# Start-up of the first layer: input load order, halved first weight chunks, and the order of the first norm's squares

A Trainium2 kernel in raw Bass, reviewed for correctness before it was run.

## The reference

~~~python
import jax, jax.numpy as jnp
from jax import lax
import numpy as np
D_MODEL = 1024
BATCH = 1
SEQ = 512
DEPTH = 2
DEC_BATCH = 1
DEC_SEQ = 32
PAST_LEN = 1024
CHUNK = 64
Q_BLOCK = 128
D_PLE = 256
SB_HEADS = 8
SB_HEAD_DIM = 64
MLA_HEADS = 8
MLA_NOPE = 64
MLA_ROPE = 32
MLA_V = 64
KV_LORA = 128
D_FF = 2816
CONV_W = 3
ROPE_THETA = 10000.0
EPS = 1e-6
SB_W = SB_HEADS * SB_HEAD_DIM
MLA_QW = MLA_HEADS * (MLA_NOPE + MLA_ROPE)
MLA_OW = MLA_HEADS * MLA_V
IN_COLS = 3 * SB_W + MLA_QW + KV_LORA + MLA_ROPE + 2 * D_MODEL
SPLIT_POINTS = (SB_W, 2 * SB_W, 3 * SB_W, 3 * SB_W + MLA_QW, 3 * SB_W + MLA_QW + KV_LORA,
                3 * SB_W + MLA_QW + KV_LORA + MLA_ROPE, 3 * SB_W + MLA_QW + KV_LORA + MLA_ROPE + D_MODEL)
SB_SCALE = SB_HEAD_DIM ** -0.5
MLA_SCALE = (MLA_NOPE + MLA_ROPE) ** -0.5
kernel_name = 'stickbreak_mla_convffn_stream_step'
def rmsnorm(x, g):
    xf = x.astype(jnp.float32)
    y = xf * lax.rsqrt(jnp.mean(xf * xf, axis=-1, keepdims=True) + EPS)
    return (y * g.astype(jnp.float32)).astype(x.dtype)
def rope(x, pos):
    half = x.shape[-1] // 2
    freqs = jnp.power(ROPE_THETA, -jnp.arange(half, dtype=jnp.float32) / half)
    ang = pos.astype(jnp.float32)[:, None] * freqs[None, :]
    shape = (1, pos.shape[0]) + (1,) * (x.ndim - 3) + (half,)
    cos, sin = jnp.cos(ang).reshape(shape), jnp.sin(ang).reshape(shape)
    xf = x.astype(jnp.float32)
    x1, x2 = xf[..., :half], xf[..., half:]
    return jnp.concatenate([x1 * cos - x2 * sin, x1 * sin + x2 * cos], axis=-1).astype(x.dtype)
def sb_attend(q, k, v, q_pos, k_pos):
    z = jnp.einsum('bqhd,bkhd->bhqk', q, k).astype(jnp.float32) * SB_SCALE
    visible = k_pos[None, :] < q_pos[:, None]
    log_1mb = jnp.where(visible, jax.nn.log_sigmoid(-z), 0.0)
    suffix = lax.cumsum(log_1mb, axis=3, reverse=True) - log_1mb
    a = jnp.where(visible, jnp.exp(jax.nn.log_sigmoid(z) + suffix), 0.0)
    return jnp.einsum('bhqk,bkhd->bqhd', a.astype(v.dtype), v)
def mla_attend(q_lat, q_rope, c_kv, k_rope, q_pos, k_pos):
    s = (jnp.einsum('bqhl,bkl->bhqk', q_lat, c_kv).astype(jnp.float32)
         + jnp.einsum('bqhr,bkr->bhqk', q_rope, k_rope).astype(jnp.float32)) * MLA_SCALE
    visible = (k_pos[None, :] // CHUNK) <= (q_pos[:, None] // CHUNK)
    p = jax.nn.softmax(jnp.where(visible, s, -jnp.inf), axis=-1)
    return jnp.einsum('bhqk,bkl->bqhl', p.astype(c_kv.dtype), c_kv)
def sweep_query_blocks(fn, qs, q_pos):
    B, S = qs[0].shape[:2]
    nb = S // Q_BLOCK
    def to_blocks(a):
        return jnp.moveaxis(a.reshape((B, nb, Q_BLOCK) + a.shape[2:]), 1, 0)
    out = lax.map(lambda args: fn(args[0], args[1]),
                  (tuple(to_blocks(a) for a in qs), q_pos.reshape(nb, Q_BLOCK)))
    out = jnp.moveaxis(out, 0, 1)
    return out.reshape((B, S) + out.shape[3:])
def trunk_layer(x, p, pos, past, lw):
    (w_in, ckv_gain, w_uk, w_uv, w_proj_sb, w_proj_mla, w_out, g_pre_mix, g_post_mix,
     g_pre_ffn, g_post_ffn, w_up, conv_w, conv_b, w_down, w_ple_gate, w_ple_proj) = lw
    B, T, _ = x.shape
    h = rmsnorm(x, g_pre_mix)
    q_sb, k_sb, v_sb, q_mla, ckv, k_rope, gate_a, gate_b = jnp.split(h @ w_in, SPLIT_POINTS, axis=-1)
    q_sb = q_sb.reshape(B, T, SB_HEADS, SB_HEAD_DIM)
    k_sb = k_sb.reshape(B, T, SB_HEADS, SB_HEAD_DIM)
    v_sb = v_sb.reshape(B, T, SB_HEADS, SB_HEAD_DIM)
    q_mla = q_mla.reshape(B, T, MLA_HEADS, MLA_NOPE + MLA_ROPE)
    q_nope, q_rope = q_mla[..., :MLA_NOPE], rope(q_mla[..., MLA_NOPE:], pos)
    ckv = rmsnorm(ckv, ckv_gain)
    k_rope = rope(k_rope, pos)
    q_lat = jnp.einsum('bthn,lhn->bthl', q_nope, w_uk)
    if past is None:
        k_pos = pos
        conv_past = jnp.zeros((B, CONV_W - 1, 2 * D_FF), x.dtype)
        o_sb = sweep_query_blocks(lambda qs, qp: sb_attend(qs[0], k_sb, v_sb, qp, k_pos), (q_sb,), pos)
        o_lat = sweep_query_blocks(lambda qs, qp: mla_attend(qs[0], qs[1], ckv, k_rope, qp, k_pos),
                                   (q_lat, q_rope), pos)
    else:
        pk, pv, pc, pr, conv_past = past
        k_all = jnp.concatenate([pk, k_sb], axis=1)
        v_all = jnp.concatenate([pv, v_sb], axis=1)
        c_all = jnp.concatenate([pc, ckv], axis=1)
        r_all = jnp.concatenate([pr, k_rope], axis=1)
        k_pos = jnp.arange(pk.shape[1] + T, dtype=jnp.int32)
        o_sb = sb_attend(q_sb, k_all, v_all, pos, k_pos)
        o_lat = mla_attend(q_lat, q_rope, c_all, r_all, pos, k_pos)
    o_mla = jnp.einsum('bthl,lhv->bthv', o_lat, w_uv)
    y_a = o_sb.reshape(B, T, SB_W) @ w_proj_sb
    y_b = o_mla.reshape(B, T, MLA_OW) @ w_proj_mla
    mix = (jax.nn.sigmoid(gate_a) * y_a + jax.nn.sigmoid(gate_b) * y_b) @ w_out
    x = x + rmsnorm(mix, g_post_mix)
    u = rmsnorm(x, g_pre_ffn) @ w_up
    u_ext = jnp.concatenate([conv_past, u], axis=1)
    uc = conv_b
    for i in range(CONV_W):
        uc = uc + u_ext[:, i:i + T] * conv_w[i]
    gate, val = uc[..., :D_FF], uc[..., D_FF:]
    f = (jax.nn.gelu(gate, approximate=True) * val) @ w_down
    x = x + rmsnorm(f, g_post_ffn)
    x = x + jax.nn.sigmoid(x @ w_ple_gate) * (p @ w_ple_proj)
    new_conv = u_ext[:, -(CONV_W - 1):]
    return x, (k_sb, v_sb, ckv, k_rope, new_conv)
def setup_inputs(seed: int = 0) -> dict:
    key = jax.random.key(seed)
    ks = jax.random.split(key, 32)
    def nrm(k, shape, scale=1.0):
        return jax.random.normal(k, shape, jnp.float32) * scale
    def gain(k, n):
        return 1.0 + 0.01 * jax.random.normal(k, (DEPTH, n), jnp.float32)
    return {
        'x_prompt': nrm(ks[0], (BATCH, SEQ, D_MODEL)),
        'x_sample': nrm(ks[1], (DEC_BATCH, DEC_SEQ, D_MODEL)),
        'p_prompt': nrm(ks[2], (DEPTH, BATCH, SEQ, D_PLE)),
        'p_sample': nrm(ks[3], (DEPTH, DEC_BATCH, DEC_SEQ, D_PLE)),
        'cache_sb_k': nrm(ks[4], (DEPTH, DEC_BATCH, PAST_LEN, SB_HEADS, SB_HEAD_DIM)),
        'cache_sb_v': nrm(ks[5], (DEPTH, DEC_BATCH, PAST_LEN, SB_HEADS, SB_HEAD_DIM)),
        'cache_mla_ckv': nrm(ks[6], (DEPTH, DEC_BATCH, PAST_LEN, KV_LORA)),
        'cache_mla_krope': nrm(ks[7], (DEPTH, DEC_BATCH, PAST_LEN, MLA_ROPE)),
        'state_ffn_conv': nrm(ks[8], (DEPTH, DEC_BATCH, CONV_W - 1, 2 * D_FF)),
        'w_in': nrm(ks[9], (DEPTH, D_MODEL, IN_COLS), D_MODEL ** -0.5),
        'ckv_gain': gain(ks[10], KV_LORA),
        'w_uk': nrm(ks[11], (DEPTH, KV_LORA, MLA_HEADS, MLA_NOPE), KV_LORA ** -0.5),
        'w_uv': nrm(ks[12], (DEPTH, KV_LORA, MLA_HEADS, MLA_V), KV_LORA ** -0.5),
        'w_proj_sb': nrm(ks[13], (DEPTH, SB_W, D_MODEL), SB_W ** -0.5),
        'w_proj_mla': nrm(ks[14], (DEPTH, MLA_OW, D_MODEL), MLA_OW ** -0.5),
        'w_out': nrm(ks[15], (DEPTH, D_MODEL, D_MODEL), D_MODEL ** -0.5),
        'g_pre_mix': gain(ks[16], D_MODEL),
        'g_post_mix': gain(ks[17], D_MODEL),
        'g_pre_ffn': gain(ks[18], D_MODEL),
        'g_post_ffn': gain(ks[19], D_MODEL),
        'w_up': nrm(ks[20], (DEPTH, D_MODEL, 2 * D_FF), D_MODEL ** -0.5),
        'conv_w': nrm(ks[21], (DEPTH, CONV_W, 2 * D_FF), CONV_W ** -0.5),
        'conv_b': nrm(ks[22], (DEPTH, 2 * D_FF), 0.01),
        'w_down': nrm(ks[23], (DEPTH, D_FF, D_MODEL), D_FF ** -0.5),
        'w_ple_gate': nrm(ks[24], (DEPTH, D_MODEL, D_MODEL), D_MODEL ** -0.5),
        'w_ple_proj': nrm(ks[25], (DEPTH, D_PLE, D_MODEL), D_PLE ** -0.5),
    }
def reference(x_prompt, x_sample, p_prompt, p_sample, cache_sb_k, cache_sb_v, cache_mla_ckv,
              cache_mla_krope, state_ffn_conv, w_in, ckv_gain, w_uk, w_uv, w_proj_sb, w_proj_mla,
              w_out, g_pre_mix, g_post_mix, g_pre_ffn, g_post_ffn, w_up, conv_w, conv_b, w_down,
              w_ple_gate, w_ple_proj):
    T_p = x_prompt.shape[1]
    T_s = x_sample.shape[1]
    past_len = cache_sb_k.shape[2]
    pos_p = jnp.arange(T_p, dtype=jnp.int32)
    pos_s = past_len + jnp.arange(T_s, dtype=jnp.int32)
    xp, xs = x_prompt, x_sample
    st_p, st_s = [], []
    for i in range(DEPTH):
        lw = (w_in[i], ckv_gain[i], w_uk[i], w_uv[i], w_proj_sb[i], w_proj_mla[i], w_out[i],
              g_pre_mix[i], g_post_mix[i], g_pre_ffn[i], g_post_ffn[i], w_up[i], conv_w[i],
              conv_b[i], w_down[i], w_ple_gate[i], w_ple_proj[i])
        xp, sp = trunk_layer(xp, p_prompt[i], pos_p, None, lw)
        past = (cache_sb_k[i], cache_sb_v[i], cache_mla_ckv[i], cache_mla_krope[i], state_ffn_conv[i])
        xs, ss = trunk_layer(xs, p_sample[i], pos_s, past, lw)
        st_p.append(sp)
        st_s.append(ss)
    sbk_p = jnp.stack([s[0] for s in st_p])
    sbv_p = jnp.stack([s[1] for s in st_p])
    ckv_p = jnp.stack([s[2] for s in st_p])
    kr_p = jnp.stack([s[3] for s in st_p])
    conv_p = jnp.stack([s[4] for s in st_p])
    sbk_s = jnp.stack([s[0] for s in st_s])
    sbv_s = jnp.stack([s[1] for s in st_s])
    ckv_s = jnp.stack([s[2] for s in st_s])
    kr_s = jnp.stack([s[3] for s in st_s])
    conv_s = jnp.stack([s[4] for s in st_s])
    return (xp, xs, sbk_p, sbv_p, ckv_p, kr_p, conv_p, sbk_s, sbv_s, ckv_s, kr_s, conv_s)
_drawn_inputs = setup_inputs
def setup_inputs(seed=0):
    import zlib
    import numpy as np
    out = dict(_drawn_inputs(seed))
    spreads = {}
    factors = {'ckv_gain': 5.378,
     'g_pre_mix': 4.326,
     'g_post_mix': 5.427,
     'g_pre_ffn': 4.95,
     'g_post_ffn': 7.569,
     'conv_b': 5.256,
     'cache_mla_ckv': 3.387,
     'cache_mla_krope': 3.044}
    for name, (base, spread) in spreads.items():
        noise = np.random.default_rng([zlib.crc32(name.encode()), seed]).standard_normal(out[name].shape)
        drawn = base * np.exp(spread * noise) if base else spread * noise
        out[name] = __import__('jax').numpy.asarray(drawn.astype(out[name].dtype))
    for name, factor in factors.items():
        out[name] = (out[name] * factor).astype(out[name].dtype)
    return out
~~~

## The kernel before

This version passed the check below.

Parts that the change does not touch are left out, as marked.

~~~python
from contextlib import ExitStack
import concourse.bass as bass
import numpy as np
from concourse import mybir
F32 = mybir.dt.float32
F32R = mybir.dt.float32r
BF16 = mybir.dt.bfloat16
ALU = mybir.AluOpType
ACT = mybir.ActivationFunctionType
P = 128
DEPTH = 2
D = 1024
KT = D // P
SEQ, DEC, PAST = 512, 32, 1024
T = SEQ + DEC
HT = T // 2
QB = SEQ // P
CB = PAST // P
TAIL = T - P
SH, SD = 8, 64
MH, NOPE, ROPE, MV, LORA = 8, 64, 32, 64, 128
CHUNK = 64
DFF = 2816
FT = DFF // P
PLE = 256
EPS = 1e-6
SB_SCALE = SD ** -0.5
MLA_SCALE = (NOPE + ROPE) ** -0.5
NEG = -1e30
PAIRS = SH // 2
CW = KT * P
FFN_PARTS = [8, 8, 6]
SLOTS = 4
RW = 24448
CHUNKS = [("v", i) for i in range(4)] + [("c", 0), ("kr", 0), ("ukuv", 0)]
# ... lines 36 to 42 left out
FFN = _up(0) + _up(1) + _down(0) + _up(2) + _down(1) + _down(2)
CHUNKS += FFN + [(n, j) for j in range(KT) for n in ("pleg", "plep")]
CHUNK_AT = {c: n for n, c in enumerate(CHUNKS)}
STREAM = [("c", 0), ("kr", 0), ("q", 0), ("k", 0), ("v", 0), ("v", 1), ("q", 1), ("k", 1), ("ukuv", 0), ("qr", 0),
# ... lines 47 to 50 left out
MIXES = [("yb", 0), ("yb", 1), ("ga", 4), ("gb", 4), ("ya", 2), ("yb", 2), ("ga", 5), ("gb", 5), ("ya", 3), ("yb", 3),
# ... lines 52 to 56 left out
ST_AT = {c: n for n, c in enumerate(STREAM)}
CACHES = [c for c in STREAM if c[0] in ("K", "V", "CC")]
NST = len(STREAM)
LOADS = [sum(KT // 2 if STREAM[m % NST][0] in ("v", "pp") else 1 for m in range(n % SLOTS, n + 1, SLOTS))
# ... lines 61 to 69 left out
V_GPM, V_GQM, V_GPF, V_GQF = 0, KT, 2 * KT, 3 * KT
V_CW = 4 * KT
V_CB = V_CW + 3 * 2 * FT
V_CG = V_CB + 2 * FT
V_ST = V_CG + 1
NV = V_ST + 2 * 2 * FT + 1
C_ONES, C_ID = 0, P
C_TRI, C_NEG1 = 2 * P, 3 * P
C_MD, C_MM, C_MT, C_MS = 4 * P, 5 * P, 6 * P, 7 * P
NCONST = 9 * P
def _q_swap(n=32):
    return [(i + n // 2) % n for i in range(n)]
def build(nc, x_in, p_in, wstream, vec, kc, vc, cct, cc, krc, consts, trig,
          y_out, k_out, v_out, c_out, kr_out, conv_out):
    top = ExitStack()
    with top:
        def sb(name, shape, dt=F32, stack=top):
            return stack.enter_context(nc.sbuf_tensor(name, shape, dt))
        ps = top.enter_context(nc.psum_tensor("ps", [P, 8, 512], F32))
# ... lines 89 to 99 left out
        with ExitStack() as shared:
            R = sb("R", [P, RW], F32R, shared)
        RF = sb("RF", [P, RW])
        with ExitStack() as shared:
            Ar = sb("Ar", [P, KT * T], F32R, shared)
        A = sb("A", [P, KT * T])
# ... lines 106 to 133 left out
        ATW = 10 * P
# ... lines 135 to 161 left out
        SW = PAST + DEC
# ... lines 163 to 183 left out
        ZB = 4
# ... lines 185 to 193 left out
            return ap.rearrange("p (r c) -> p r c", r=2)
        def at_view(x, qb):
            o = qb * (qb + 1) // 2 * P
            return at[:, x, :, o:o + P * (qb + 1)]
        def backward(ap, n):
            return ap[:, n - 1::-1]
        late = RF[:, 0:4 * P]
        start_sq = [A[:, j * T:(j + 1) * T] for j in range(KT)]
        R_POS, R_NEG, R_MLA, R_MAX = range(4)
        XL = KT // 4
        units = [("s", t, qb) for t in (0, 1) for qb in range(QB)] + [("S", 0, 0)]
        units += [("s", t, qb) for t in (2, 3) for qb in range(QB)] + [("S", 1, 0)]
        NS = len(units)
        units += [("m", t, qb) for t in range(PAIRS) for qb in range(QB)] + [("M", 0, 0), ("M", 1, 0)]
        NU = len(units)
        STEPS = NU + 1
        def start(br, t):
            return units.index((br, t, 0))
        def spread(tiles, quotas):
# ... lines 213 to 218 left out
        FILL = spread([("v", 1), ("q", 1), ("k", 1), ("qr", 0), ("v", 2), ("q", 2), ("k", 2), ("qr", 1), ("v", 3), ("q", 3), ("k", 3),
# ... lines 220 to 223 left out
        AFTER = {0: [("vt", 0)], 1: [("ct", 0)], 2: [("vt", 1)], 6: [("vt", 2)], 11: [("vt", 3)], 13: [("ukt", 0)], 14: [("ot", 0)],
                 15: [("kv", 0)], 20: [("kv", 1)], 21: [("ot", 1)], 22: [("ql", 0)], 24: [("kv", 2)], 26: [("ql", 1)],
                 28: [("kv", 3)], 30: [("ql", 2)], 32: [("ql", 3)]}
        AHEAD = {start(br, t) + d: [("pv" + h + br, t)] for br in "sm" for t in range(PAIRS) for h, d in (("a", 3), ("b", 5))}
# ... lines 228 to 238 left out
        EVENTS = []
# ... lines 240 to 275 left out
        UPPER = {("nm", 1): (6, 7), ("nm", 2): (4, 5), ("nm", 3): (6, 7), ("nm", 0): (6, 7), ("upg", 1): (6, 7),
                 ("pleg", 2): (4, 5), ("pleg", KT - 1): (4, 5), ("q", 0): (4, 5), ("k", 0): (6, 7)}
        PT, BANKS, BEFORE, FRESH = [], {}, {}, {}
# ... lines 279 to 293 left out
        AT = {t: n for n, t in enumerate(PT)}
# ... lines 295 to 302 left out
        ACT_ONLY = {"qr", "rt", "ukt", "sv", "nm", "out", "plep"}
        DVE_ONLY = {"c", "kr", "v", "ga", "gb", "ya", "yb", "upg", "upv"}
# ... lines 305 to 328 left out
        EARLY = [t for s in range(NS) for t, i in fills(s) if i == 3 and t[0] in ("ga", "gb")]
        LATE = [t for s in range(NS, STEPS) for t, i in fills(s) if i == 3 and t[0] in ("ga", "gb")]
        GATES = EARLY + LATE + [t for t in MIXES if t[0] in ("ga", "gb")]
        ROPES = {("kr", 0): 0, ("qr", 0): 1, ("qr", 1): 2}
        names = ("w_hi w_lo p_done act_read dve_read vec_in trig_in act_step dve_step "
                 "sq_done acc_done rstd_done xn_used rt_set c_sq k_scaled xn_hi xn_lo r_mul x_add sq2_done sq2_sum zeroed "
                 "v_raw v_st k_raw k_st "
                 "z_done w_done b_done r_done a_done at_tr at_hi at_lo "
                 "ones_set cache_used "
                 "x_st x_back c_hi c_lo c_st rope_done rope_hi rope_lo kr_st "
                 "m_neg e_done p_scaled sig "
                 "mi_raw mi_hi mi_lo conv0 tail_done conv2 gelu_done g_raw g_hi g_lo "
                 "p_in p_hi p_lo conv_st").split()
        with ExitStack() as st:
            pre = {n: st.enter_context(nc.semaphore(n)) for n in
                   ("con_in", "late_in", "x_in0", "x_in1", "x_in2", "x_in3", "made", "eps_made", "squares", "added", "summed", "logs", "roots",
                    "y_st")}
            SS = [{n: st.enter_context(nc.semaphore(f"{n}_{l}")) for n in names} for l in range(DEPTH)]
            raw_in = [st.enter_context(nc.semaphore(f"raw_in{i}")) for i in range(SLOTS)]
            block = st.enter_context(nc.Block())
            @block.sync
            def _(sp_):
                sp_.dma_start(vv[:], vec[0]).then_inc(SS[0]["vec_in"], 16)
                for i in range(4):
                    sp_.dma_start(xT[:, XL * i:XL * (i + 1)],
                                  x_in[XL * i * P:XL * (i + 1) * P].rearrange("(k p) t -> p k t", p=P)).then_inc(pre[f"x_in{i}"], 16)
                    if i == 0:
                        sp_.dma_start(con[:], consts[:, 0:2 * P]).then_inc(pre["con_in"], 16)
                    if i in (0, 2):
                        c = STREAM[i // 2]
                        sp_.dma_start(raw[:, i // 2, 1], wstream[0, CHUNK_AT[c]]).then_inc(raw_in[i // 2], 16)
                sp_.dma_start(mix[:, 0:2, 0:T], trig.rearrange("p (a t) -> p a t", a=2)).then_inc(SS[0]["trig_in"], 16)
                sp_.dma_start(late, consts[:, C_MD:C_MD + 4 * P]).then_inc(pre["late_in"], 16)
                x_dram = y_out.rearrange("(k p) t -> p k t", p=P)
                for layer in range(DEPTH):
                    S, old = SS[layer], SS[layer - 1]
                    state = [2 if layer == 0 else 0]
                    def source(c):
                        if c[0] == "K":
                            return kc[layer, :, :, c[1] * P:(c[1] + 1) * P].rearrange("b p n -> p b n")
                        if c[0] == "V":
                            h, g = c[1] % 2, c[1] // 2
                            return vc[layer, 4 * h:4 * h + 4, :, 2 * g * P:2 * (g + 1) * P].rearrange("b p f -> p b f")
                        if c[0] == "CT":
                            return cct[layer, :, c[1] * 512:(c[1] + 1) * 512]
                        if c[0] == "CR":
# ... lines 375 to 378 left out
                    def load_to(n):
                        while state[0] < n:
# ... lines 381 to 383 left out
                            if n_raw >= SLOTS:
                                sem, value = released(STREAM[(n_raw - SLOTS) % NST])
                                sp_.wait_ge((S if i >= SLOTS else old)[sem], value)
                            if c[0] == "v":
                                f = slice(c[1] * P, (c[1] + 1) * P)
# ... lines 389 to 397 left out
                            else:
                                if c[0] in ("K", "V"):
                                    dst = dst.rearrange("p (b n) -> p b n", b=CB if c[0] == "K" else CB // 2)
                                sp_.dma_start(dst, source(c)).then_inc(arrived, 16)
                            state[0] += 1
                    load_to(ST_AT[("out", 3)])
                    sp_.wait_ge(S["mi_raw"], KT)
                    if layer > 0:
                        sp_.wait_ge(S["x_st"], 16)
                    sp_.dma_start(xT[:], x_dram if layer > 0 else x_in.rearrange("(k p) t -> p k t", p=P)).then_inc(S["x_back"], 16)
                    sp_.dma_start(mix[:, 0:2, 0:T], p_in[layer].rearrange("(k p) t -> p k t", p=P)).then_inc(S["p_in"], 16)
                    load_to(ST_AT[("down", len(FFN_PARTS) - 1, 2)])
                    sp_.wait_ge(S["tail_done"], 2 * FT)
                    sp_.dma_start(conv_out[layer], ctail[:]).then_inc(S["conv_st"], 16)
                    if layer < DEPTH - 1:
                        load_to(ST_AT[("pleg", 5)])
                        sp_.wait_ge(S["r_mul"], 2 * KT)
                        sp_.wait_ge(S["xn_lo"], 3 * KT)
                        sp_.dma_start(vv[:], vec[layer + 1]).then_inc(SS[layer + 1]["vec_in"], 16)
                        sp_.dma_start(mix[:, 0:2, 0:T], trig.rearrange("p (a t) -> p a t", a=2)).then_inc(SS[layer + 1]["trig_in"], 16)
                    load_to(NST)
                    sp_.wait_ge(S["conv_st"], 16)
                    if layer == DEPTH - 1:
                        for j in range(KT):
                            sp_.wait_ge(S["dve_read"], dread(("pleg", j)))
                            sp_.dma_start(x_dram[:, j], xT[:, j]).then_inc(pre["y_st"], 16)
                        sp_.wait_ge(pre["y_st"], 16 * KT)
            @block.gpsimd
            def _(pool):
                for layer in range(DEPTH):
                    S, old = SS[layer], SS[layer - 1]
                    PINNED = {("ukuv", 0): ukuv, ("CT", 0): ct_s[0], ("CT", 1): ct_s[1], ("CR", 0): cr_s[0], ("CR", 1): cr_s[1]}
                    for c, ch in enumerate(STREAM):
                        w = chunk_floats(ch)
                        dst = PINNED[ch] if ch in PINNED else wsp[:, ring_slot(layer, ch)]
                        n_raw = layer * NST + c
                        part = raw[:, n_raw % SLOTS, 1, 0:w]
                        pool.wait_ge(raw_in[n_raw % SLOTS], 16 * LOADS[n_raw])
                        if ch == ("CR", 0):
                            pool.wait_ge(S["p_done"], AT[("kv", PAIRS - 1)] + 1)
                        elif ch == ("CR", 1):
                            pool.wait_ge(S["p_done"], AT[("sv", 1)] + 1)
                        elif ch[0] == "CT":
                            pool.wait_ge(S["z_done"], start("m", PAIRS - 1))
                            pool.wait_ge(S["p_done"], AT[("ql", PAIRS - 2)] + 1)
                        elif ch == ("ukuv", 0) and layer > 0:
                            pool.wait_ge(old["dve_read"], dread(("pleg", KT - 1)))
                        if ch == ("upg", 1):
                            pool.wait_ge(S["x_add"], KT - 1)
                        if ch == ("kr", 0) and layer == 0:
                            pool.wait_ge(S["xn_lo"], 6)
                        if ch == ("q", 0) and layer > 0:
                            pool.wait_ge(S["xn_lo"], KT)
                        if ch == ("pleg", 3):
                            pool.wait_ge(S["x_add"], 2 * KT)
                        nc.gpsimd.tensor_copy(dst[:, 0, 0:w], part).then_inc(S["w_hi"], 1)
                        pool.wait_ge(S["w_hi"], c + 1)
                        nc.gpsimd.tensor_tensor(dst[:, 1, 0:w], part, dst[:, 0, 0:w].bitcast(F32),
                                                ALU.subtract).then_inc(S["w_lo"], 1)
            @block.scalar
            def _(act):
                nc.scalar.preload_act_table_set("natural_log_exp_and_others")
                act.wait_ge(SS[0]["vec_in"], 16)
                for k in range(KT):
                    act.wait_ge(pre[f"x_in{k // XL}"], 16)
                    nc.scalar.activation(xn[:, 0, k], xT[:, k], ACT.Copy,
                                         scale=vv[:, V_GPM + k:V_GPM + k + 1]).then_inc(SS[0]["xn_hi"], 1)
                    nc.scalar.activation(start_sq[k], xT[:, k], ACT.Square).then_inc(pre["squares"], 1)
                act.wait_ge(pre["eps_made"], 1)
                act.wait_ge(pre["summed"], 1)
                nc.scalar.activation(halves(rstd[:]), ps[:, 6:8, 0:HT], ACT.Ln, bias=epsb[:],
                                     scale=1.0 / D).then_inc(pre["logs"], 1)
                act.wait_ge(pre["logs"], 1)
                nc.scalar.activation(rstd[:], rstd[:], ACT.Exp, scale=-0.5).then_inc(pre["roots"], 1)
                x_dram = y_out.rearrange("(k p) t -> p k t", p=P)
                for layer in range(DEPTH):
                    S, old = SS[layer], SS[layer - 1]
                    ac = nc.scalar.activation
                    def tile(t):
# ... lines 477 to 492 left out
                    def next_hi(j):
                        new = SS[layer + 1]
                        act.wait_ge(new["vec_in"], 16)
                        if j < KT - 1:
                            act.wait_ge(S["xn_used"], j + 1)
                        else:
                            act.wait_ge(S["p_done"], AT[("pleg", KT - 1)] + 1)
                        ac(xn[:, 0, j], xT[:, j], ACT.Copy, scale=vv[:, V_GPM + j:V_GPM + j + 1]).then_inc(new["xn_hi"], 1)
                    def qk_tile(t):
                        z = tile(t)
# ... lines 503 to 675 left out
                    if layer > 0:
                        act.dma_start(x_dram, xT[:]).then_inc(S["x_st"], 16)
                    c_tile()
                    act.wait_ge(S["zeroed"], 2)
# ... lines 680 to 690 left out
                    else:
                        act.wait_ge(S["xn_lo"], KT)
                    for s in range(STEPS):
                        if s < NS:
# ... lines 695 to 743 left out
                    for j in range(KT):
                        act.wait_ge(S["x_add"], j + 1)
                        ac(xn[:, 0, j], xT[:, j], ACT.Copy, scale=vv[:, V_GPF + j:V_GPF + j + 1]).then_inc(S["xn_hi"], 1)
                        if j == 0:
                            ple_tile(2)
                            ple_tile(3)
                        if j >= 2:
                            act.wait_ge(S["sq2_sum"], j - 1)
                        ac(sq[j % 2], xT[:, j], ACT.Square).then_inc(S["sq2_done"], 1)
                    rsqrt(("nm", 2), D)
                    def u_tile(t):
# ... lines 755 to 757 left out
                        act.wait_ge(S["dve_read"], dread(t))
                        ac(e[:, 2 + SEQ:4 + SEQ], vv[:, V_ST + 2 * f:V_ST + 2 * f + 2], ACT.Copy).then_inc(S["act_step"], 1)
                        at_end = mix[:, 0:6].rearrange("p a b -> p (a b)")[:, (T + 4) * v + SEQ:(T + 4) * v + SEQ + 4 + 2 * DEC]
                        ac(ctail[:, f].rearrange("p (a b) -> p a b", a=2),
# ... lines 762 to 767 left out
                        ac(uc[v], e[:, 0:T + 2], ACT.Identity, scale=vv[:, V_CW + f:V_CW + f + 1],
                           bias=vv[:, V_CB + f:V_CB + f + 1]).then_inc(S["conv0"], 1)
                    def g_place(j):
                        i = 0 if j < _F0[1] else 1 if j < _F0[2] else 2
# ... lines 772 to 801 left out
                    for j in range(KT):
                        act.wait_ge(S["x_add"], KT + j + 1)
                        ac(xn[:, 0, j], xT[:, j], ACT.Copy).then_inc(S["xn_hi"], 1)
                        if j == 0:
                            ple_tile(6)
# ... lines 807 to 822 left out
                        nc.scalar.preload_act_table_set("natural_log_exp_and_others")
                        rsqrt(("nm", 0), D)
                    act.wait_ge(S["v_st"], 32 * PAIRS)
                    act.wait_ge(S["k_st"], 16 * PAIRS)
                    act.wait_ge(S["c_st"], 16)
                    act.wait_ge(S["kr_st"], 16)
            @block.vector
            def _(dve):
                nc.vector.memset(epsb[:], EPS).then_inc(pre["eps_made"], 1)
                dve.wait_ge(pre["con_in"], 16)
                nc.vector.tensor_copy(masks[:, 0], ident).then_inc(pre["made"], 1)
                dve.wait_ge(SS[0]["vec_in"], 16)
                for k in range(KT):
                    dve.wait_ge(SS[0]["xn_hi"], k + 1)
                    nc.vector.scalar_tensor_tensor(xn[:, 1, k], xT[:, k], vv[:, V_GPM + k:V_GPM + k + 1], xn[:, 0, k].bitcast(F32),
                                                   ALU.mult, ALU.subtract).then_inc(SS[0]["xn_lo"], 1)
                    if k >= 4:
                        if k > 4:
                            dve.wait_ge(pre["added"], k - 4)
                        dve.wait_ge(pre["squares"], k)
                        nc.vector.tensor_tensor(acc[:], start_sq[2] if k == 4 else acc[:], start_sq[k - 1],
                                                ALU.add).then_inc(pre["added"], 1)
                dve.wait_ge(pre["added"], KT - 4)
                dve.wait_ge(pre["squares"], KT)
                nc.vector.tensor_tensor(acc[:], acc[:], start_sq[KT - 1], ALU.add).then_inc(pre["added"], 1)
                dve.wait_ge(pre["late_in"], 16)
                nc.vector.tensor_copy(masks[:, 1:5].rearrange("p a b -> p (a b)"), late).then_inc(pre["made"], 1)
                for layer in range(DEPTH):
                    S, old = SS[layer], SS[layer - 1]
                    v = nc.vector
                    steps = [0]
                    def link(ins):
                        steps[0] += 1
                        ins.then_inc(S["dve_step"], 1)
                        dve.wait_ge(S["dve_step"], steps[0])
                    def lo(dst, src, hi, sem, scale=1.0):
                        ins = v.scalar_tensor_tensor(dst, src, scale, hi.bitcast(F32), ALU.mult, ALU.subtract)
                        if sem is not None:
                            ins.then_inc(S[sem], 1)
                    def add_squares(norm, j):
# ... lines 863 to 866 left out
                        if j == 0:
                            v.tensor_copy(acc[:], sq[0]).then_inc(S["acc_done"], 1)
                        else:
                            dve.wait_ge(S["acc_done"], n)
                            v.tensor_tensor(acc[:], acc[:], sq[j % 2], ALU.add).then_inc(S["acc_done"], 1)
                    if layer == 0:
                        dve.wait_ge(pre["roots"], 1)
                    else:
                        dve.wait_ge(old["rstd_done"], 5)
# ... lines 876 to 879 left out
                    v.memset(qr_smp.bitcast(F32), 0.0).then_inc(S["zeroed"], 1)
                    def times_rstd(dst, t):
                        dve.wait_ge(S["p_done"], AT[t] + 1)
                        return v.tensor_tensor(dst, ptile(t), halves(rstd[:]), ALU.mult)
# ... lines 884 to 912 left out
                    def rope_rotate(n, t):
# ... lines 914 to 921 left out
                        link(v.tensor_tensor(rope[0], rope[0], cos, ALU.mult))
                        v.tensor_tensor(rope[0], rope[0], rope[1], ALU.add).then_inc(S["rope_done"], 1)
                    def rope_low(n):
                        dve.wait_ge(S["rope_hi"], n + 1)
# ... lines 926 to 1104 left out
                    def gated_b(j):
# ... lines 1106 to 1110 left out
                        if j > 0:
                            dve.wait_ge(S["mi_lo"], j)
                        v.tensor_tensor(tmp[0], tmp[1], gate_at(("ga", j)), ALU.add).then_inc(S["mi_raw"], 1)
                        dve.wait_ge(S["mi_hi"], j + 1)
                        lo(mixin[:, 1, j], tmp[0], mixin[:, 0, j], "mi_lo")
# ... lines 1116 to 1140 left out
                    def residual(gain, which, n0, last, then):
# ... lines 1142 to 1150 left out
                        for j in range(KT):
# ... lines 1152 to 1155 left out
                            dve.wait_ge(S["r_mul"], n0 + j + 1)
                            v.tensor_tensor(xT[:, j], xT[:, j], tmp[j % 2], ALU.add).then_inc(S["x_add"], 1)
                            if j > 0:
                                low(j - 1)
                        low(KT - 1)
                    residual(V_GQM, 2, 0, ("out", KT - 1), V_GPF)
                    def u_tile(t):
# ... lines 1163 to 1169 left out
                        v.tensor_tensor(e[:, 2 + HT:2 + SEQ], z[:, 1, 0:SEQ - HT], rstd[:, HT:SEQ], ALU.mult)
                        v.tensor_tensor(e[:, 4 + SEQ:4 + T], z[:, 1, SEQ - HT:HT], rstd[:, SEQ:T], ALU.mult).then_inc(S["dve_read"], 1)
                    def taps(t):
                        w, j = t[0] == "upv", t[1]
# ... lines 1174 to 1177 left out
                        v.scalar_tensor_tensor(uc[w], uext[w][:, 2:T + 4], vv[:, V_CW + 4 * FT + f:V_CW + 4 * FT + f + 1],
                                               uc[w], ALU.mult, ALU.add).then_inc(S["conv2"], 1)
                    def g_low(part, j):
                        dve.wait_ge(S["g_hi"], j + 1)
                        lo(g_s[part % 2][:, 1, j - _F0[part]], gt, g_s[part % 2][:, 0, j - _F0[part]], "g_lo")
                    dve.wait_ge(S["rstd_done"], 3)
                    for part in (0, 1, "d0", 2, "d1", "d2"):
# ... lines 1185 to 1201 left out
                        elif part != "d0":
                            i = int(part[1])
                            for j in range(KT):
# ... lines 1205 to 1209 left out
                                dve.wait_ge(S["p_done"], AT[t] + 1)
                                v.tensor_tensor(halves(fT[:, j]), ptile(t), halves(fT[:, j]), ALU.add).then_inc(S["dve_read"], 1)
                                if i == 2 and j > 0:
                                    add_squares(1, j - 1)
                    residual(V_GQF, 4, KT, ("down", 2, KT - 1), None)
                    for j in range(KT):
                        z = ptile(("pleg", j))
                        dve.wait_ge(S["act_read"], max(aread(("pleg", j)), aread(("plep", j))))
                        link(v.tensor_tensor(z, z, halves(ple[:, j]), ALU.mult))
                        v.tensor_tensor(halves(xT[:, j]), z, halves(xT[:, j]), ALU.add).then_inc(S["dve_read"], 1)
                        if j >= 1 and layer < DEPTH - 1:
                            add_squares(2, j - 1)
                        if layer < DEPTH - 1:
                            for i in range(KT - 2) if j == KT - 2 else (KT - 2, KT - 1) if j == KT - 1 else ():
                                dve.wait_ge(SS[layer + 1]["xn_hi"], i + 1)
                                v.scalar_tensor_tensor(xn[:, 1, i], xT[:, i], vv[:, V_GPM + i:V_GPM + i + 1], xn[:, 0, i].bitcast(F32),
                                                       ALU.mult, ALU.subtract).then_inc(SS[layer + 1]["xn_lo"], 1)
            @block.tensor
            def _(pe):
                pe.wait_ge(pre["con_in"], 16)
                for k in range(2):
                    pe.wait_ge(pre["squares"], k + 1)
                    for h in range(2):
                        pe.matmul(ps[:, 6 + h, 0:HT], ones, start_sq[k][:, h * HT:(h + 1) * HT], start=(k == 0), stop=False,
                                  skip_group_check=True)
                for layer in range(DEPTH):
                    S, old = SS[layer], SS[layer - 1]
                    PARTS = ((0, 0), (0, 1), (1, 0))
                    def banks_free(t):
                        if layer > 0:
                            for o in {last[i] for i in FRESH[t]}:
                                pe.wait_ge(old["act_read"], aread(o))
                                pe.wait_ge(old["dve_read"], dread(o))
                        elif t == ("k", 0):
                            pe.wait_ge(pre["logs"], 1)
                        ra = max([aread(o) for o in BEFORE[t]], default=0)
                        rd = max([dread(o) for o in BEFORE[t]], default=0)
                        if ra:
                            pe.wait_ge(S["act_read"], ra)
                        if rd:
                            pe.wait_ge(S["dve_read"], rd)
                    def project(t, chunk, rhs, nk, k0=0, ready=None, ks=None, used=None):
                        ks = range(nk) if ks is None else ks
                        if ks[0] == 0:
                            banks_free(t)
                            pe.wait_ge(S["w_lo"], ST_AT[chunk] + 1)
                        w = wsp[:, ring_slot(layer, chunk)]
                        z = ptile(t)
                        for k in ks:
                            if ready is not None:
                                pe.wait_ge(S[ready[0]], ready[1] + k + 1)
                            for x, y in PARTS:
                                for h in range(2):
                                    mm = pe.matmul(z[:, h], w[:, x, (k0 + k) * P:(k0 + k + 1) * P],
                                                   rhs[:, y, k, h * HT:(h + 1) * HT],
                                                   start=(k == 0 and (x, y) == (0, 0)), stop=(k == nk - 1 and x == 1))
                            if used is not None and k < nk - 1:
# ... lines 1267 to 1272 left out
                    def squares_sum(norm, t, S=S):
# ... lines 1274 to 1282 left out
                        mm.then_inc(S["p_done"], 1)
                    def together(tiles, ready, extra=None, late=None, lag=0):
                        def step(t, k):
                            w, z = wsp[:, ring_slot(layer, t)], ptile(t)
                            if k == 0:
                                banks_free(t)
                                pe.wait_ge(S["w_lo"], ST_AT[t] + 1)
                            for x, y in PARTS:
                                for h in range(2):
# ... lines 1292 to 1296 left out
                        for k in range(KT):
                            pe.wait_ge(S["xn_lo"], ready + k + 1)
                            for t in tiles:
                                step(t, k)
# ... lines 1301 to 1331 left out
                    def sample_scores(n, g):
                        pe.wait_ge(S["dve_read"], dread(("k", 2 * g + 1)))
                        for p in range(2):
                            k = wsp[:, ring_slot(layer, ("K", 2 * g + p))]
                            pe.wait_ge(S["w_lo"], ST_AT[("K", 2 * g + p)] + 1)
                            for hb in range(2):
                                for i, (x, y) in enumerate(PARTS):
# ... lines 1339 to 1343 left out
                        for p in range(2):
                            for i, (x, y) in enumerate(PARTS):
                                pe.matmul(z, q_smp[:, x, 2 * g + p], k_tail[:, y, 2 * g + p], start=(p == 0 and i == 0), stop=False)
                        pe.matmul(z, masks[:, 4], ident_b[:, P - DEC:P], start=False, stop=True).then_inc(S["z_done"], 1)
                    def turn(n):
                        br, t, qb = units[n]
# ... lines 1350 to 1353 left out
                        if br in "SM":
                            pe.transpose(bank(tail(n))[0:DEC, 0:P], bt[:, n % 2, PAST:SW], ident).then_inc(S["p_done"], 1)
                            for kb in range(CB):
                                mm = pe.transpose(ps[:, ZB + 2 * (n % 2) + kb // QB, (kb % QB) * P:(kb % QB + 1) * P],
# ... lines 1358 to 1366 left out
                    def sample_values(t):
# ... lines 1368 to 1370 left out
                        for kb in range(CB + 1):
                            for i, (x, y) in enumerate(PARTS):
# ... lines 1373 to 1378 left out
                                if kb % QB == 0 and i == 0:
                                    pe.wait_ge(S["w_lo"], ST_AT[c] + 1)
                                val = wsp[:, ring_slot(layer, c)].rearrange("p x (b f) -> p x b f", b=QB)[:, y, kb % QB]
                                mm = pe.matmul(bank(t)[:, 0:2 * P], aT_s[:, x, kb * P:(kb + 1) * P], val,
# ... lines 1383 to 1412 left out
                    def kv_tile(t):
                        banks_free(t)
                        p = slice(t[1] * P, (t[1] + 1) * P)
                        if t[1] == 0:
                            pe.wait_ge(S["w_lo"], ST_AT[("ukuv", 0)] + 1)
                            pe.wait_ge(S["act_read"], aread(("ukt", 0)))
                            pe.wait_ge(S["c_lo"], 1)
# ... lines 1420 to 1458 left out
                    def latent_scores(n, g):
                        if g == 0:
                            pe.wait_ge(S["dve_read"], dread(("ql", PAIRS - 1)))
                            pe.wait_ge(S["w_lo"], ST_AT[("CT", 1)] + 1)
                        for c in (0, 1, 2):
                            if c == 2:
# ... lines 1465 to 1473 left out
                    def uk_turn(t):
                        banks_free(t)
                        pe.wait_ge(S["w_lo"], ST_AT[("ukuv", 0)] + 1)
                        for x in range(2):
                            for p in range(PAIRS):
                                mm = pe.transpose(bank(t, x)[:, p * P:(p + 1) * P], ukuv[:, x, p * P:(p + 1) * P].bitcast(F32), ident)
                        mm.then_inc(S["p_done"], 1)
                    def ct_turn(t):
                        banks_free(t)
                        pe.wait_ge(S["dve_read"], dread(("cn", 0)))
                        pe.transpose(bank(t)[0:DEC, 0:P], craw[:, SEQ:T], ident).then_inc(S["p_done"], 1)
                    def out_turn(t):
                        banks_free(t)
# ... lines 1487 to 1490 left out
                    def rstd_turn(t):
                        banks_free(t)
                        pe.wait_ge(S["rt_set"], 1)
                        for i in range(QB):
                            pe.transpose(bank(t)[:, i * P:(i + 1) * P], rstd[:, i * P:(i + 1) * P], ident)
                        pe.transpose(bank(t, 1)[:, 0:P], sq[1][:, 0:P], ident).then_inc(S["p_done"], 1)
                    def late_sum(k):
                        if k == KT - 3:
                            squares_sum(2, ("nm", 0), old)
                    if layer == 0:
                        project(("c", 0), ("c", 0), xn, KT, ready=("xn_lo", 0))
                        project(("kr", 0), ("kr", 0), xn, KT)
                        pe.wait_ge(pre["added"], KT - 3)
                        for h in range(2):
                            mm = pe.matmul(ps[:, 6 + h, 0:HT], ones, acc[:, h * HT:(h + 1) * HT], start=False, stop=True,
                                           skip_group_check=True)
                        mm.then_inc(pre["summed"], 1)
                    else:
                        together([("c", 0), ("kr", 0)], 0, late_sum)
                    project(("q", 0), ("q", 0), xn, KT)
                    pe.wait_ge(S["c_sq"], 1)
                    sums(("cn", 0), sq[0])
# ... lines 1513 to 1515 left out
                    if layer == 0:
                        pe.wait_ge(pre["made"], 2)
                    for s in range(STEPS):
                        if s < NS:
# ... lines 1520 to 1546 left out
                    pe.wait_ge(S["at_lo"], NU)
                    pe.wait_ge(S["w_lo"], ST_AT[("CC", 0)] + 1)
                    c_tok, z = wsp[:, ring_slot(layer, ("CC", 0))], bank(("ol", 0))[:, 0:2 * P]
                    for kb in range(CB):
# ... lines 1551 to 1608 left out
def _shape_constants():
# ... lines 1610 to 1618 left out
    c[:, C_MS:C_MS + 2 * P] = np.tile(one, (1, SH))
# ... lines 1620 to 1626 left out
    trig = np.concatenate([np.tile(np.concatenate([cs, cs]), (4, 1)),
                           np.tile(np.concatenate([-sn, sn]), (4, 1))], axis=1).astype(np.float32)
    return c, trig
def _stream(w):
# ... lines 1631 to 1638 left out
    for n, c in enumerate(CHUNKS):
# ... lines 1640 to 1646 left out
        elif kind == "kr":
            a = tiles(np.tile(win[:, at["r"]:at["ga"]], (1, 4)))
# ... lines 1649 to 1672 left out
_W = ("w_in", "w_uk", "w_uv", "w_proj_sb", "w_proj_mla", "w_out", "w_up", "w_down", "w_ple_gate", "w_ple_proj")
def _feature_major(rows):
    return rows.reshape(-1, P).T
def kernel(**inputs):
# ... lines 1677 to 1689 left out
    ins = {
# ... lines 1691 to 1698 left out
        "krc": np.tile(rk, (1, 4, 1)),
# ... lines 1700 to 1706 left out
    for name, x in ins.items():
        x = np.ascontiguousarray(x)
        arrays[f"in_{name}"] = x
        args.append(nc.dram_tensor(f"in_{name}", x.shape, mybir.dt.from_np(x.dtype), kind="ExternalInput").ap())
    for name, shape in outs.items():
        args.append(nc.dram_tensor(f"out_{name}", shape, F32, kind="ExternalOutput").ap())
# ... lines 1713 to 1728 left out
~~~

## The change

The change shortens the time before the first projection can run. The first weight chunk is loaded and split into its high and low parts in two halves, the input arrives one 128-row tile at a time, and the gain vector comes in on the scalar queue. The scalar engine makes all high parts of the normalised input before the squares, and the tensor engine starts the `c` projection before it begins summing squares. The third weight chunk is loaded up front with the first two, and in layer 0 a wait that holds back its split is added.

~~~diff
--- before.py
+++ after.py
@@ -199,9 +199,8 @@
             return ap[:, n - 1::-1]
         late = RF[:, 0:4 * P]
         start_sq = [A[:, j * T:(j + 1) * T] for j in range(KT)]
         R_POS, R_NEG, R_MLA, R_MAX = range(4)
-        XL = KT // 4
         units = [("s", t, qb) for t in (0, 1) for qb in range(QB)] + [("S", 0, 0)]
         units += [("s", t, qb) for t in (2, 3) for qb in range(QB)] + [("S", 1, 0)]
         NS = len(units)
         units += [("m", t, qb) for t in range(PAIRS) for qb in range(QB)] + [("M", 0, 0), ("M", 1, 0)]
@@ -340,30 +339,30 @@
                  "mi_raw mi_hi mi_lo conv0 tail_done conv2 gelu_done g_raw g_hi g_lo "
                  "p_in p_hi p_lo conv_st").split()
         with ExitStack() as st:
             pre = {n: st.enter_context(nc.semaphore(n)) for n in
-                   ("con_in", "late_in", "x_in0", "x_in1", "x_in2", "x_in3", "made", "eps_made", "squares", "added", "summed", "logs", "roots",
+                   ("con_in", "late_in", *(f"x_in{k}" for k in range(KT)), "c_in", "half_hi", "half_lo", "made", "eps_made", "squares", "added", "summed", "logs", "roots",
                     "y_st")}
             SS = [{n: st.enter_context(nc.semaphore(f"{n}_{l}")) for n in names} for l in range(DEPTH)]
             raw_in = [st.enter_context(nc.semaphore(f"raw_in{i}")) for i in range(SLOTS)]
             block = st.enter_context(nc.Block())
             @block.sync
             def _(sp_):
-                sp_.dma_start(vv[:], vec[0]).then_inc(SS[0]["vec_in"], 16)
-                for i in range(4):
-                    sp_.dma_start(xT[:, XL * i:XL * (i + 1)],
-                                  x_in[XL * i * P:XL * (i + 1) * P].rearrange("(k p) t -> p k t", p=P)).then_inc(pre[f"x_in{i}"], 16)
-                    if i == 0:
-                        sp_.dma_start(con[:], consts[:, 0:2 * P]).then_inc(pre["con_in"], 16)
-                    if i in (0, 2):
-                        c = STREAM[i // 2]
-                        sp_.dma_start(raw[:, i // 2, 1], wstream[0, CHUNK_AT[c]]).then_inc(raw_in[i // 2], 16)
+                first = wstream[0, CHUNK_AT[STREAM[0]]]
+                sp_.dma_start(raw[:, 0, 1, 0:CW // 2], first[:, 0:CW // 2]).then_inc(pre["c_in"], 16)
+                for k in range(KT):
+                    sp_.dma_start(xT[:, k], x_in[k * P:(k + 1) * P]).then_inc(pre[f"x_in{k}"], 16)
+                    if k == 0:
+                        sp_.dma_start(raw[:, 0, 1, CW // 2:CW], first[:, CW // 2:CW]).then_inc(raw_in[0], 16)
+                sp_.dma_start(raw[:, 1, 1], wstream[0, CHUNK_AT[STREAM[1]]]).then_inc(raw_in[1], 16)
+                sp_.dma_start(con[:], consts[:, 0:2 * P]).then_inc(pre["con_in"], 16)
+                sp_.dma_start(raw[:, 2, 1], wstream[0, CHUNK_AT[STREAM[2]]]).then_inc(raw_in[2], 16)
+                sp_.dma_start(late, consts[:, C_MD:C_MD + 4 * P]).then_inc(pre["late_in"], 16)
                 sp_.dma_start(mix[:, 0:2, 0:T], trig.rearrange("p (a t) -> p a t", a=2)).then_inc(SS[0]["trig_in"], 16)
-                sp_.dma_start(late, consts[:, C_MD:C_MD + 4 * P]).then_inc(pre["late_in"], 16)
                 x_dram = y_out.rearrange("(k p) t -> p k t", p=P)
                 for layer in range(DEPTH):
                     S, old = SS[layer], SS[layer - 1]
-                    state = [2 if layer == 0 else 0]
+                    state = [3 if layer == 0 else 0]
                     def source(c):
                         if c[0] == "K":
                             return kc[layer, :, :, c[1] * P:(c[1] + 1) * P].rearrange("b p n -> p b n")
                         if c[0] == "V":
@@ -431,8 +430,21 @@
                         w = chunk_floats(ch)
                         dst = PINNED[ch] if ch in PINNED else wsp[:, ring_slot(layer, ch)]
                         n_raw = layer * NST + c
                         part = raw[:, n_raw % SLOTS, 1, 0:w]
+                        if layer == 0 and ch in STREAM[0:2]:
+                            if c == 0:
+                                pool.wait_ge(pre["c_in"], 16)
+                            else:
+                                pool.wait_ge(raw_in[1], 16)
+                                pool.wait_ge(S["xn_lo"], KT - 1)
+                            w = CW // 2
+                            nc.gpsimd.tensor_copy(dst[:, 0, 0:w], part[:, 0:w]).then_inc(pre["half_hi"], 1)
+                            pool.wait_ge(pre["half_hi"], c + 1)
+                            nc.gpsimd.tensor_tensor(dst[:, 1, 0:w], part[:, 0:w], dst[:, 0, 0:w].bitcast(F32),
+                                                    ALU.subtract).then_inc(pre["half_lo"], 1)
+                            part = part[:, w:2 * w]
+                            dst = dst[:, :, w:2 * w]
                         pool.wait_ge(raw_in[n_raw % SLOTS], 16 * LOADS[n_raw])
                         if ch == ("CR", 0):
                             pool.wait_ge(S["p_done"], AT[("kv", PAIRS - 1)] + 1)
                         elif ch == ("CR", 1):
@@ -443,26 +455,29 @@
                         elif ch == ("ukuv", 0) and layer > 0:
                             pool.wait_ge(old["dve_read"], dread(("pleg", KT - 1)))
                         if ch == ("upg", 1):
                             pool.wait_ge(S["x_add"], KT - 1)
-                        if ch == ("kr", 0) and layer == 0:
-                            pool.wait_ge(S["xn_lo"], 6)
-                        if ch == ("q", 0) and layer > 0:
-                            pool.wait_ge(S["xn_lo"], KT)
+                        if ch == ("q", 0):
+                            if layer == 0:
+                                pool.wait_ge(pre["added"], KT - 4)
+                            else:
+                                pool.wait_ge(S["xn_lo"], KT)
                         if ch == ("pleg", 3):
                             pool.wait_ge(S["x_add"], 2 * KT)
                         nc.gpsimd.tensor_copy(dst[:, 0, 0:w], part).then_inc(S["w_hi"], 1)
                         pool.wait_ge(S["w_hi"], c + 1)
                         nc.gpsimd.tensor_tensor(dst[:, 1, 0:w], part, dst[:, 0, 0:w].bitcast(F32),
                                                 ALU.subtract).then_inc(S["w_lo"], 1)
             @block.scalar
             def _(act):
+                act.dma_start(vv[:], vec[0]).then_inc(SS[0]["vec_in"], 16)
                 nc.scalar.preload_act_table_set("natural_log_exp_and_others")
                 act.wait_ge(SS[0]["vec_in"], 16)
                 for k in range(KT):
-                    act.wait_ge(pre[f"x_in{k // XL}"], 16)
+                    act.wait_ge(pre[f"x_in{k}"], 16)
                     nc.scalar.activation(xn[:, 0, k], xT[:, k], ACT.Copy,
                                          scale=vv[:, V_GPM + k:V_GPM + k + 1]).then_inc(SS[0]["xn_hi"], 1)
+                for k in range(KT):
                     nc.scalar.activation(start_sq[k], xT[:, k], ACT.Square).then_inc(pre["squares"], 1)
                 act.wait_ge(pre["eps_made"], 1)
                 act.wait_ge(pre["summed"], 1)
                 nc.scalar.activation(halves(rstd[:]), ps[:, 6:8, 0:HT], ACT.Ln, bias=epsb[:],
@@ -828,24 +843,21 @@
                     act.wait_ge(S["kr_st"], 16)
             @block.vector
             def _(dve):
                 nc.vector.memset(epsb[:], EPS).then_inc(pre["eps_made"], 1)
-                dve.wait_ge(pre["con_in"], 16)
-                nc.vector.tensor_copy(masks[:, 0], ident).then_inc(pre["made"], 1)
                 dve.wait_ge(SS[0]["vec_in"], 16)
                 for k in range(KT):
                     dve.wait_ge(SS[0]["xn_hi"], k + 1)
                     nc.vector.scalar_tensor_tensor(xn[:, 1, k], xT[:, k], vv[:, V_GPM + k:V_GPM + k + 1], xn[:, 0, k].bitcast(F32),
                                                    ALU.mult, ALU.subtract).then_inc(SS[0]["xn_lo"], 1)
-                    if k >= 4:
-                        if k > 4:
-                            dve.wait_ge(pre["added"], k - 4)
-                        dve.wait_ge(pre["squares"], k)
-                        nc.vector.tensor_tensor(acc[:], start_sq[2] if k == 4 else acc[:], start_sq[k - 1],
-                                                ALU.add).then_inc(pre["added"], 1)
-                dve.wait_ge(pre["added"], KT - 4)
-                dve.wait_ge(pre["squares"], KT)
-                nc.vector.tensor_tensor(acc[:], acc[:], start_sq[KT - 1], ALU.add).then_inc(pre["added"], 1)
+                dve.wait_ge(pre["con_in"], 16)
+                nc.vector.tensor_copy(masks[:, 0], ident).then_inc(pre["made"], 1)
+                for k in range(3, KT):
+                    if k > 3:
+                        dve.wait_ge(pre["added"], k - 3)
+                    dve.wait_ge(pre["squares"], k + 1)
+                    nc.vector.tensor_tensor(acc[:], start_sq[2] if k == 3 else acc[:], start_sq[k],
+                                            ALU.add).then_inc(pre["added"], 1)
                 dve.wait_ge(pre["late_in"], 16)
                 nc.vector.tensor_copy(masks[:, 1:5].rearrange("p a b -> p (a b)"), late).then_inc(pre["made"], 1)
                 for layer in range(DEPTH):
                     S, old = SS[layer], SS[layer - 1]
@@ -1225,14 +1237,8 @@
                                 v.scalar_tensor_tensor(xn[:, 1, i], xT[:, i], vv[:, V_GPM + i:V_GPM + i + 1], xn[:, 0, i].bitcast(F32),
                                                        ALU.mult, ALU.subtract).then_inc(SS[layer + 1]["xn_lo"], 1)
             @block.tensor
             def _(pe):
-                pe.wait_ge(pre["con_in"], 16)
-                for k in range(2):
-                    pe.wait_ge(pre["squares"], k + 1)
-                    for h in range(2):
-                        pe.matmul(ps[:, 6 + h, 0:HT], ones, start_sq[k][:, h * HT:(h + 1) * HT], start=(k == 0), stop=False,
-                                  skip_group_check=True)
                 for layer in range(DEPTH):
                     S, old = SS[layer], SS[layer - 1]
                     PARTS = ((0, 0), (0, 1), (1, 0))
                     def banks_free(t):
@@ -1251,8 +1257,13 @@
                     def project(t, chunk, rhs, nk, k0=0, ready=None, ks=None, used=None):
                         ks = range(nk) if ks is None else ks
                         if ks[0] == 0:
                             banks_free(t)
+                            if layer == 0 and chunk in STREAM[0:2]:
+                                pe.wait_ge(pre["half_lo"], ST_AT[chunk] + 1)
+                            else:
+                                pe.wait_ge(S["w_lo"], ST_AT[chunk] + 1)
+                        elif layer == 0 and chunk in STREAM[0:2]:
                             pe.wait_ge(S["w_lo"], ST_AT[chunk] + 1)
                         w = wsp[:, ring_slot(layer, chunk)]
                         z = ptile(t)
                         for k in ks:
@@ -1497,10 +1508,18 @@
                     def late_sum(k):
                         if k == KT - 3:
                             squares_sum(2, ("nm", 0), old)
                     if layer == 0:
-                        project(("c", 0), ("c", 0), xn, KT, ready=("xn_lo", 0))
-                        project(("kr", 0), ("kr", 0), xn, KT)
+                        project(("c", 0), ("c", 0), xn, KT, ready=("xn_lo", 0), ks=range(0, 4))
+                        project(("c", 0), ("c", 0), xn, KT, ready=("xn_lo", 0), ks=range(4, KT))
+                        pe.wait_ge(pre["con_in"], 16)
+                        for k in range(2):
+                            pe.wait_ge(pre["squares"], k + 1)
+                            for h in range(2):
+                                pe.matmul(ps[:, 6 + h, 0:HT], ones, start_sq[k][:, h * HT:(h + 1) * HT], start=(k == 0), stop=False,
+                                          skip_group_check=True)
+                        project(("kr", 0), ("kr", 0), xn, KT, ks=range(0, 4))
+                        project(("kr", 0), ("kr", 0), xn, KT, ks=range(4, KT))
                         pe.wait_ge(pre["added"], KT - 3)
                         for h in range(2):
                             mm = pe.matmul(ps[:, 6 + h, 0:HT], ones, acc[:, h * HT:(h + 1) * HT], start=False, stop=True,
                                            skip_group_check=True)
~~~

## The check

The check is the build for the chip, then a run in the instruction-level simulator with its race detector on. The run must end, and the outputs must be finite and agree with the reference within bounds. The ways it can end:

A. it passes
B. a data race: two accesses to the same memory (SBUF, PSUM or DRAM) that nothing orders, a PSUM bank conflict among them
C. a semaphore race: a wait that different increments can meet, or an increment or clear that is not ordered with a wait and can change what the wait sees
D. deadlock or hang: instructions wait on each other for ever, whether the build finds the cycle, the simulator stops, or the run times out
E. NaN or inf turns up in an output or on the way
F. wrong values: finite, but they differ from the reference by more than the check allows
G. a read of memory that was never written or still holds another tile's data, or an access out of bounds
H. the build refuses the kernel: no space, an operand or instruction that the hardware rules do not allow, or a check of the builder such as low-precision accumulation
I. the chip stops the program with an error

## The review, before the run

**Weight halves (most changed).** `first[:, 0:CW // 2]` lands under `c_in`. The second half adds 16 to `raw_in[0]`.
- The slot-0 total stays at one load's worth. `16 * LOADS[0]` is 16, and the later `v` loads count on from there.
- The pool waits on `c_in`, splits columns 0..511 and raises `half_hi` and `half_lo`. It then slices `part` and `dst` to columns 512..1023 and waits for `raw_in[0]`.
- `w_hi` and `w_lo` still rise once per chunk, so `pool.wait_ge(S["w_hi"], c + 1)` holds.
- `half_hi` reaches 1 and then 2, matching `c + 1`. The copy-to-subtract dependence is waited on in both halves.
- The incoming second-half DMA and the pool's first-half work touch disjoint bytes.

**PE side.** `project` with `ks=range(0, 4)` reads weight columns 0..511 and waits `half_lo >= ST_AT[chunk] + 1`, which is 1 for `c` and 2 for `kr`. The `range(4, KT)` call takes the `elif` and waits on `w_lo`.
- `start` is true only at k=0 and `stop` only at k=7, so each tile remains one accumulation group.
- The `p_done` increment in `project` is not visible. `ks` and the `ks[0] == 0` guard already existed, so partial calls were supported. A double increment here would shift every later `AT` count, so this is the least certain place.

**Raw slot reuse.** Chunk 4 reuses slot 0 after `released(c)`. The PE has then waited on `half_lo` and `w_lo`, or the pool has passed both halves in order. Either way the first half is finished.

**Third chunk.** `raw[:, 2, 1]` receives `STREAM[2]` = `("q", 0)` with 16 on `raw_in[2]`, and `state` starts at 3. It is loaded exactly once.

**Squares.** ACT raises `squares` from 1 to 8 after all `xn_hi`.
- DVE runs k=3..7. The first trip adds tiles 2 and 3 after `squares >= 4`; each later trip waits `added >= k - 3`, which covers the read of `acc`.
- `added` ends at 5, equal to the PE's `KT - 3`. Tiles 0 and 1 come from the PE, so all eight are summed once.

**PSUM.** The partial sum opens in banks 6 and 7 after `c` and stays open across `kr`. Previously it stayed open across both, so neither projection can own those banks. `("k", 0)` still waits on `logs`.

**Deadlock.**
- `kr` on the pool waits `xn_lo >= 7`, which needs only the x loads, the load of `vv`, ACT and DVE.
- `q` waits `added >= 4`, which needs `squares >= 7` and `con_in`. Neither depends on the pool.
- PE waits in order for `c`, `con_in`, `squares`, `kr`, `added`. ACT waits on `summed` only after all its squares. There is no cycle.

**Constants and gains.** `con` is read by the PE for `ones` and by DVE for `ident`, each after its own `con_in` wait. `vv` is now loaded from the ACT queue with a single 16 on `vec_in`; ACT and DVE both wait on it. `late` is still the last preliminary DVE copy, so later writers of that region see the same order as before.

**Reuse of A.** All readers of `start_sq` finish before `summed`, which precedes `logs` and `roots`. ACT and DVE enter the layer after those.

**Shapes and names.** `xT[:, k]` and `x_in[k * P:(k + 1) * P]` are both [128, 544]. Both visible uses of `XL` are replaced.

**Semaphore count.** 128 per-layer, 4 raw and 21 preliminary make 153. The Trainium skill's main kernel guide gives 256 per NeuronCore.

**Numerics.** The hi/lo split and the order of the sums are unchanged.

A 89%, B 4%, C 1%, D 2%, E 0.5%, F 1.5%, G 1%, H 1%, I 0%

Forecast: A

## The result

The version passed the check. It also gave the right result on a Trainium2 chip.

## Which parts matter

Each of these was run through the same check:

- the change without its part at lines 435 to 450 (from `pool.wait_ge(raw_in[n_raw % SLOTS], 16 * LOADS[n_raw])`) of the kernel before: deadlocked ("DeadlockException: Deadlock detected! / simulate(): machine quiescent with 28 timeline(s) still parked — deadlock: /   core 0 I-1910: parked on SemWait { wait: SyncWait { sync_type: semaphore, id: 117, ant_name: Some("summed"), wait_mode: sem_ge_imm, wait_value: Some(1), wait_reg: None }, receive_overhead_ns: 8 }")
- the change without its part at lines 832 to 847 (from `dve.wait_ge(pre["con_in"], 16)`) of the kernel before: passed the check

## Why

The pass and the chip run show the whole change giving the right result. Two runs with a part left out test two of its pieces.

**Half chunks between pool and PE.** The pool raises `half_lo` after columns 0 to 511 of `c` and `kr`, and `w_lo` after the rest. The first `project` call of each tile waits `pe.wait_ge(pre["half_lo"], ST_AT[chunk] + 1)`, which is 1 and then 2. The second call takes `elif layer == 0 and chunk in STREAM[0:2]` and waits on `w_lo`. PE therefore reads columns 0 to 511 while the pool may still write 512 to 1023, and the bytes are disjoint. Without the `elif`, nothing would order the PE's reads of the second half after the pool's writes (not run).

**The first run with a part left out** restored the old pool lines.
- The pool then raises only `w_hi` and `w_lo`, so nothing increments `half_lo`.
- In PE code order, the wait on `half_lo` stands in the first `project(("c", 0), ...)` call. The matmul that raises `summed` comes later, after both `c` calls, the `con_in` wait, the squares matmuls and both `kr` calls.
- In ACT code order, `act.wait_ge(pre["summed"], 1)` stands after all eight squares.
- So PE waits on an increment that no longer exists, and ACT waits for PE. The printed line shows the wait for `summed` with value 1. That PE is stopped at `half_lo` follows from the code, since its line is not printed.

**Two loads into one raw slot.** The halves use `c_in` and `raw_in[0]`, each with one increment of 16. The Trainium skill's page "DMA: Bandwidth & Descriptors" says that when two DMAs in flight share a semaphore, a wait can be met by a mixture of their partial increments. One shared semaphore here could have let the pool read columns that had not landed (not run).

**Preloaded chunks.** `state = [3 if layer == 0 else 0]` matches the three chunks issued by hand, with one total of 16 on each of `raw_in[0]`, `raw_in[1]` and `raw_in[2]`. Leaving 2 would have loaded the third chunk twice (not run).

**Squares.** ACT raises `squares` only after all eight `xn_hi`. The vector loop waits `pre["squares"], k + 1` before reading `start_sq[k]`, and `added` ends at 5, which is PE's `KT - 3`.

**The second run with a part left out** restored the old vector order and passed. In that order `added` also ends at 5, and `squares` never depends on the vector engine, so the sum is the same. The wait graph differs, since the first `xn_lo` then follows `con_in` and the last three follow some of the `squares` waits, but it has no cycle. Moving the adds and the `con_in` wait is therefore not needed for correctness.

**PSUM banks 6 and 7.** The partial sum opens with `start=(k == 0)`, stays open across `kr`, and closes after `added`. The PSUM page says a `first_mm` matmul clears the written bits of its whole bank in the quadrants it writes. A projection starting there in between would lose the partial sum. The old order already kept this group open across both projections.

**Not settled.** How the partial `project` calls raise `p_done` is in lines left out; the pass shows only that the counts come out right. The `kr` and `q` pool waits were put back only together with the half split, so their own effect is unknown. No run shows whether the start-up became shorter.

## On a chip

Little is left open on correctness, because this version also gave the right result on a Trainium2 chip. One good chip run does not cover every timing; the DMA page says the engines of one DMA finish independently, so the margin rests, among other things, on each wait for a start-up load being for the full 16, as the waits shown have it. Nothing shown gives a speed on the chip.

## The review in hindsight

The forecast was right. The deciding step was to pair each new wait with its new increment: "`half_hi` reaches 1 and then 2, matching `c + 1`", with `half_lo` 1 for `c` and 2 for `kr` on PE, and the second call on `w_lo`. The run without the pool part confirms that the PE side depends on the pool's new increments.

The walk through `added` was sound too: five increments, and `q` needing `squares` to reach 7 with no dependence on the pool. The run with the old vector order adds that the order itself was not essential, which the review neither claimed nor denied.

It named the `p_done` increment in `project` as the least certain place, because those lines are left out. That was fair, and the pass removed the doubt.

One thin spot: it recorded that the first half lands under `c_in` and the second under `raw_in[0]`, but did not say why they need different semaphores. That separation is what makes a wait for 16 mean that this half has landed.

## What to carry to other kernels

When a producer's work is split in two, list every new wait beside the line that raises its semaphore: here, removing the producer side alone stopped the machine, and the printed wait was on a different semaphore further down the chain. Give two DMAs in flight that are waited for separately their own semaphores, because the DMA page says partial increments of one can satisfy a wait meant for the other. When work is only reordered, check that the totals stay the same, that the new wait graph has no cycle, that each read is still ordered after its write and that each overwrite is still ordered after the earlier reads and writes of the same memory; the old vector order changed the wait graph here and still passed.
